# A change to a kernel

A Trainium2 kernel in raw Bass. Each change is traced through the code before it is run; then its result is given, and at the end why.

## The inputs

From the reference program:

~~~python
D_MODEL = 1024
BATCH = 1
SEQ = 512
DEPTH = 1
GLA_HEADS = 4
GLA_DK = 128
GLA_DV = 256
GLA_GATE_RANK = 16
GLA_TAU = 16.0
GLA_CHUNK = 64
NSA_HEADS = 8
NSA_GROUPS = 2
NSA_REP = NSA_HEADS // NSA_GROUPS
NSA_DH = 64
NSA_CMP_LEN = 32
NSA_CMP_STRIDE = 16
NSA_SLC_LEN = 64
NSA_N_SEL = 16
NSA_WINDOW = 512
NSA_Q_BLOCK = 128
D_FF = 2816
RMS_EPS = 1e-6
NEG = -1e30
GLA_QK_W = GLA_HEADS * GLA_DK
GLA_V_W = GLA_HEADS * GLA_DV
NSA_Q_W = NSA_HEADS * NSA_DH
NSA_KV_W = NSA_GROUPS * NSA_DH
NSA_GATE_W = NSA_HEADS * 3
IN_SPLITS = (GLA_QK_W, GLA_QK_W, GLA_V_W, GLA_V_W, GLA_GATE_RANK,
             NSA_Q_W, NSA_KV_W, NSA_KV_W, NSA_KV_W, NSA_KV_W, NSA_KV_W, NSA_KV_W,
             NSA_GATE_W, D_MODEL, D_MODEL)
IN_WIDTH = 4 * GLA_QK_W // 2 + 2 * GLA_V_W + GLA_GATE_RANK + NSA_Q_W + 6 * NSA_KV_W + NSA_GATE_W + 2 * D_MODEL
GRID_W = 64
D_MIX = D_MODEL
D_CONV = D_MIX // 2
D_ATTN = D_MIX - D_CONV
HEAD_DIM = 64
N_HEADS = D_ATTN // HEAD_DIM
CONV_WIDTH = 31
def setup_inputs(seed=0):
    out = dict(first_inputs(seed))
    for name, value in second_inputs(seed + 1).items():
        if name != "x":
            out[name + "_2"] = value
    return out
def setup_inputs(seed=0):
    import zlib
    import numpy as np
    out = dict(_drawn_inputs(seed))
    spreads = {}
    factors = {'nsa_cmp_pe_k': 8.0,
     'norm1_g_2': 8.0,
     'q_norm_g_2': 8.0,
     'k_norm_g_2': 8.0,
     'rpb_2': 8.0,
     'dw_bias_2': 20.001,
     'conv_ln_g_2': 29.197,
     'conv_ln_b_2': 31.276,
     'norm2_g_2': 5.865}
    for name, (base, spread) in spreads.items():
        noise = np.random.default_rng([zlib.crc32(name.encode()), seed]).standard_normal(out[name].shape)
        drawn = base * np.exp(spread * noise) if base else spread * noise
        out[name] = jnp.asarray(drawn.astype(out[name].dtype))
    for name, factor in factors.items():
        out[name] = (out[name] * factor).astype(out[name].dtype)
    return out
~~~

## The kernel

This version passes the check below. Parts that the changes do not touch are left out, as marked.

~~~python
from contextlib import ExitStack
import numpy as np
import concourse.bass as bass
from concourse import mybir
ALU = mybir.AluOpType
ACT = mybir.ActivationFunctionType
F32 = mybir.dt.float32
F32R = mybir.dt.float32r
I32 = mybir.dt.int32
AX = mybir.AxisListType
P = 128
S = 512
TT = S // P
D = 1024
KD = D // P
FF = 2816
KF = FF // P
EPS = 1e-6
NEG = -1e30
GH, DK, DV, RANK, TAU, CH = 4, 128, 256, 16, 16.0, 64
NCH = S // CH
NH, NG, DH = 8, 2, 64
NR = NH // NG
CL, CST = 32, 16
NCMP = (S - CL) // CST + 1
NCP = 32
GATE_ROW = 32
GW, GR, NAC = 64, 8, 16
NACH = 16
QC = 16
KC = 32
TAPS = 31
HP = TAPS // 2
# ... lines 34 to 41 stand in the diff
CB = 8
CW = CB * P
NBANK = 4
class Phase:
    def __init__(self, name, nt, k, c0, t0, b0):
        self.name, self.nt, self.k, self.c0, self.t0, self.b0 = name, nt, k, c0, t0, b0
# ... lines 48 to 51 left out
        self.nc4 = len(self.starts4)
# ... lines 53 to 58 left out
    def last_chunk(self, tile):
        return self.chunk_of(tile, self.k - 1)[0] + 1
# ... lines 61 to 67 left out
PH, NCHUNK, NTILE, NBLOCK = plan()
# ... lines 69 to 116 left out
def two_blocks_kernel(nc, A):
    with ExitStack() as ctx:
        def sb(name, shape, dt=F32, scope=ctx):
            return scope.enter_context(nc.sbuf_tensor(name, shape, dt))
        sems = {}
        def sem(name):
            if name not in sems:
                sems[name] = ctx.enter_context(nc.semaphore(name))
            return sems[name]
        xT = sb("xT", [P, KD, S])
# ... lines 127 to 129 left out
        aH = sb("aH", [P, KD, S], F32R)
        aL = sb("aL", [P, KD, S], F32R)
# ... lines 132 to 136 left out
        nr = sb("nr", [P, S])
# ... lines 138 to 140 left out
        pj = sb("pj", [P, 35, S], F32, sc1)
        kcT = sb("kcT", [P, NCP], F32, sc1)
        vcS = sb("vcS", [NG * NCP, P], F32, sc1)
# ... lines 144 to 146 left out
        hid = sb("hid", [P, 2, NCMP], F32, sc1)
        w2k = sb("w2k", [P, DH], F32, sc1)
        w2v = sb("w2v", [P, DH], F32, sc1)
        wa2 = sb("wa2", [RANK, GH * DK], F32, sc1)
# ... lines 151 to 155 left out
        xs = pj[:, 27:35, :].rearrange("p a s -> p (a s)").rearrange("p (t d) -> p t d", t=TT)
        with ExitStack() as gla:
            bT = sb("bT", [P, GH, S], F32, gla)
# ... lines 159 to 163 left out
            attnT = sb("attnT", [P, TT, P], F32, gla)
# ... lines 165 to 187 left out
        with ExitStack() as ffn:
            fH = sb("fH", [P, KF, S], F32R, ffn)
            fL = sb("fL", [P, KF, S], F32R, ffn)
            z2T = sb("z2T", [P, KD, S], F32, ffn)
        with ExitStack() as sc2:
# ... lines 193 to 196 left out
            bt = sb("bt", [P, NH, GR, BM], F32, sc2)
# ... lines 198 to 201 left out
            s2, p2 = sp2[:, 0:3], sp2[:, 3:6]
            vst = sp2[:, 0:TT]
            pT2 = sb("pT2", [P, 2, GR * KC], F32, sc2)
            nm2 = sb("nm2", [P, 16], F32, sc2)
# ... lines 206 to 213 stand in the diff
            return ct[:, at:at + w]
        def vec(name, i=0):
            return pv[:, PV_AT[name] + i:PV_AT[name] + i + 1]
        ident, ones = cst("ident"), cst("ones")
        biasg = [cst("bias0"), cst("bias1")]
        biasc = cst("biasc").rearrange("p (i g n) -> p i g n", g=NG, n=NCP)
        maskc = cst("maskc").rearrange("p (i g n) -> p i g n", g=NG, n=NCP)
        maskn = cst("maskn").rearrange("p (i c) -> p i c", c=KC)
        GROUPS = [(g, br, i) for g in range(NG) for br in range(2) for i in range(TT)]
        NST = len(GROUPS)
        NSQ = NST + 1
        STEPS2 = [(pp, hf, i) for pp in range(2) for hf in range(2) for i in range(TT)]
        NS2 = len(STEPS2)
# ... lines 227 to 232 stand in the diff
        MBANK = (1, 7)
# ... lines 234 to 240 stand in the diff
                sp.dma_start(raw[:, c_slot, :], A["w"][:, bass.ds(block0 * P, CW)])\
                    .then_inc(sem(f"w_landed{c_slot}"), 16)
            for p in PH.values():
                n4 = p.nt // 4
                if p.c0 == 0:
                    for j in range(4):
                        load(j % 2, j - 1 if j >= 2 else None, p.starts4[j])
                with sp.Fori(1 if p.c0 == 0 else 0, n4) as it:
                    for j in range(p.nc4):
                        load((p.c0 + j) % 2, it * p.nc4 + (p.c0 + j - 1), it * p.blocks4 + (p.b0 + p.starts4[j]))
# ... lines 251 to 260 stand in the diff
                pool.wait_ge(sem("w_hi"), n)
                pool.tensor_tensor(wL[:, c_slot, :], raw[:, c_slot, :], wH[:, c_slot, :].bitcast(F32),
                                   ALU.subtract).then_inc(sem("w_lo"), 1)
            def lows(c0, c1):
                with pool.Fori(0, (c1 - c0) // 2) as it:
                    for j in range(2):
                        low((c0 + j) % 2, it * 2 + (c0 + j + 1))
                if (c1 - c0) % 2:
                    low((c1 - 1) % 2, c1)
            def add_residual(name):
                for kt in range(KD):
                    pool.wait_ge(sem(name + "_mul"), kt + 1)
                    pool.tensor_tensor(xT[:, kt, :], xT[:, kt, :], tmp[:, kt % 2, :], ALU.add).then_inc(sem(name), 1)
# ... lines 274 to 298 left out
            pool.wait_ge(sem("gla_fin"), 2 * GH)
# ... lines 300 to 305 left out
            pool.memset(bt[:], 0.0).then_inc(sem("bt_zero"), 1)
# ... lines 307 to 321 left out
            pool.wait_ge(sem("bt_landed"), 16 * QC)
# ... lines 323 to 332 left out
        def _(act):
            act.dma_start(ct[:], A["ct"]).then_inc(sem("ct_landed"), 16)
            act.dma_start(pv[:], A["pv"]).then_inc(sem("pv_landed"), 16)
            act.dma_start(wa2[:], A["wa2"]).then_inc(sem("small_landed"), 16)
# ... lines 337 to 340 left out
            for name, dst in (("w2k", w2k), ("w2v", w2v)):
                for g in range(NG):
                    act.dma_start(dst[g * DH:(g + 1) * DH], A[name]).then_inc(sem("small_landed"), 16)
            act.preload_act_table_set("natural_log_exp_and_others")
            def high(c_slot, landed, used):
                act.wait_ge(sem(f"w_landed{c_slot}"), landed)
                if used is not None:
                    act.wait_ge(sem("chunk_done"), used)
                act.activation(wH[:, c_slot, :], raw[:, c_slot, :], ACT.Copy).then_inc(sem("w_hi"), 1)
            def ahead(p, j, it=0, last=False):
                if last and p.c0 + p.nc4 * (p.nt // 4 - 1) + j + 2 >= NCHUNK:
                    act.wait_ge(sem("chunk_done"), it * p.nc4 + (p.c0 + j + 1))
                    return
                s = (p.c0 + j) % 2
                n = (p.c0 + j) // 2 + 2
                act.wait_ge(sem(f"w_landed{s}"), it * (p.nc4 * 8) + 16 * n)
                act.wait_ge(sem("chunk_done"), it * p.nc4 + (p.c0 + j + 1))
                act.activation(wH[:, s, :], raw[:, s, :], ACT.Copy).then_inc(sem("w_hi"), 1)
            def ahead_beside(p, j, it, per):
                s = (p.c0 + j) % 2
                act.wait_ge(sem(f"w_landed{s}"), it * (per * 8) + 16 * ((p.c0 + j) // 2 + 2))
                act.wait_ge(sem("chunk_done"), it * per + (p.c0 + j + 1))
                act.activation(wH[:, s, :], raw[:, s, :], ACT.Copy).then_inc(sem("w_hi"), 1)
            def gemm(p, evict=None, mid=None):
                def body(it, tiles, base, last=False, mid=None):
                    q = 0
                    for t in range(tiles):
                        while q < p.last_chunk(t):
                            ahead(p, base * p.nc4 // 4 + q, it, last)
                            q += 1
                        if mid is not None and t == 1:
                            mid()
                        if evict is not None:
                            evict(it, base + t)
                n4 = p.nt // 4
                if mid is not None:
                    body(0, 4, 0, mid=mid)
                    with act.Fori(1, n4) as it:
                        body(it, 4, 0)
                elif p.name == PHASES[-1][0]:
                    with act.Fori(0, n4 - 1) as it:
                        body(it, 4, 0)
                    body(n4 - 1, 4, 0, True)
                else:
                    with act.Fori(0, n4) as it:
                        body(it, 4, 0)
                if p.nt % 4:
                    body(0, p.nt % 4, n4 * 4)
# ... lines 389 to 394 left out
            def rsqrt(n, rows=P, r=nr):
                act.wait_ge(sem("nx_ready"), n)
                act.activation(r[0:rows, :], nx[0:rows, :], ACT.Ln).then_inc(sem("ln_ready"), 1)
                act.wait_ge(sem("ln_ready"), n)
                act.activation(r[0:rows, :], r[0:rows, :], ACT.Exp, scale=-0.5).then_inc(sem("nr_ready"), 1)
            def high_of_x(use, gain, ready=None, norm=None):
                for kt in range(KD):
                    if ready is not None:
                        act.wait_ge(sem(ready), kt + 1)
                    act.activation(aH[:, kt, :], xT[:, kt, :], ACT.Copy, scale=vec(gain, kt))\
                        .then_inc(sem(use + "_hi"), 1)
                for kt in range(KD if norm is not None else 0):
                    square(norm * KD + kt, lambda: xT[:, kt, :])
            high(0, 16, None)
# ... lines 409 to 432 stand in the diff
                act.wait_ge(sem("gla_head"), h + 1)
                act.activation(qe[:], bh, ACT.Exp, scale=1 / TAU).then_inc(sem("gla_exp"), 1)
                act.activation(ke[:], bh, ACT.Exp, scale=-1 / TAU).then_inc(sem("gla_exp"), 1)
                act.activation(dec[:], bT[:, bass.ds(h, 1), CH - 1::CH], ACT.Exp, scale=1 / TAU)\
                    .then_inc(sem("gla_exp"), 1)
                act.activation(tmp[:], pj[:, bass.ds(h * 2 + GV, 2), :], ACT.Copy).then_inc(sem("gla_v"), 1)
# ... lines 439 to 452 left out
            act.wait_ge(sem("gla_head"), GH + 1)
            act.activation(pj[:, GRR:GRR + KD, :], pj[:, GRR:GRR + KD, :], ACT.Silu).then_inc(sem("r_silu"), 1)
            act.preload_act_table_set("natural_log_exp_and_others")
            act.activation(rs4, bT[:], ACT.Ln).then_inc(sem("gla_rs"), 1)
            act.wait_ge(sem("gla_rs"), 1)
            act.activation(rs4, rs4, ACT.Exp, scale=-0.5).then_inc(sem("gla_rs"), 1)
            with act.Fori(0, NR) as r:
# ... lines 460 to 476 left out
                act.activation(pj[:, bass.ds(r + NQ, 1), :], B[4][:].unsqueeze(1), ACT.Copy).then_inc(sem("nsa_out"), 1)
            act.wait_ge(sem("gla_fin"), 2 * GH)
            for kt in range(KD):
                act.activation(aH[:, kt, :], pj[:, GRR + kt, :], ACT.Copy).then_inc(sem("og_hi"), 1)
            def gate(dst, tiles):
                act.wait_ge(sem("bank_free"), NBANK + PH["mgn"].t0 + tiles)
                act.activation(dst, dst, ACT.Sigmoid).then_inc(sem("gates_mix"), 1)
            gate(sg, KD)
            def gate_and_split():
                gate(sgn, 2 * KD)
                for kt in range(KD // 2):
                    act.activation(onH[:, kt, :], pj[:, NQ + kt, :], ACT.Copy).then_inc(sem("on_hi"), 1)
            gemm(PH["pg"], mid=gate_and_split)
            def high_mix(it, t):
                act.wait_ge(sem("bank_free"), it * 4 + (NBANK + PH["pn"].t0 + t + 1))
# ... lines 492 to 494 left out
            def square_of(p, u, src):
                def after(it, t):
                    square(u * KD + t, lambda: src[:, bass.ds(it * 4 + t, 1), :].rearrange("p o s -> p (o s)"), it,
                           (sem("bank_free"), it * 4 + (NBANK + p.t0 + t + 1)))
# ... lines 499 to 528 left out
            rsqrt(4)
            high_of_x("h3", "g_norm1", "res2", 4)
            p = PH["in2"]
            for t in range(8):
                ahead(p, t)
                if t == 1:
                    rsqrt(5)
# ... lines 536 to 546 stand in the diff
                .then_inc(sem("conv_mul"), 1)
            def taps(it, t, n):
                for u in range(t, t + n):
                    act.wait_ge(sem("conv_add"), it * 6 + u)
                    act.sem_inc(sem("act_held"), 1)
                    act.activation(tmp[:, u % 2, :], up[:, 3, bass.ds(it * 6 + u, S)], ACT.Copy,
                                   scale=pv[:, bass.ds(it * 6 + (w + u), 1)]).then_inc(sem("conv_mul"), 1)
            with act.Fori(0, 4) as it:
                for j in range(2):
                    ahead_beside(p, 8 + j, it, 2)
                    taps(it, 1 + 3 * j, 3)
                    act.wait_ge(sem("bank_free"), it * 2 + (NBANK + p.t0 + 9 + j))
# ... lines 559 to 562 left out
            def spread_values(j):
                act.wait_ge(sem("bank_free"), NBANK + p.t0 + 17 + j)
                if j:
                    act.wait_ge(sem("na_VT"), j)
                for i in range(TT):
                    act.activation(vst[:, i, :].rearrange("p (r c) -> p r c", r=GR),
                                   pk[:, 16 + j, :].rearrange("p (r c) -> p r c", r=GR)[:, :, KEY_BASE[i]:KEY_BASE[i] + KC],
                                   ACT.Copy).then_inc(sem("na_vst"), 1)
            def values(j):
                act.wait_ge(sem("na_VT"), j + 1)
                for b in range(2):
                    act.activation(VS[:, 2 * b:2 * b + 2, :, j * P:(j + 1) * P],
# ... lines 575 to 580 stand in the diff
            taps(0, 29, 2)
            values(0)
            spread_values(1)
            ahead(p, 18)
            values(1)
            act.preload_act_table_set("natural_log_exp_and_others")
            rsqrt(6, NACH, ssum)
# ... lines 588 to 593 left out
            with act.Fori(0, 2) as it:
                def queries_keys(pp):
                    act.activation(q2[:, pp, :].rearrange("p (i r c) -> p i r c", i=TT, r=GR),
                                   pk[:, bass.ds(it * 2 + (pp + 8), 1), :].rearrange("p o (r i c) -> p (o i) r c", r=GR, i=TT),
                                   ACT.Copy, scale=DH ** -0.5).then_inc(sem("na_qk"), 1)
# ... lines 599 to 629 left out
            for j in range(4):
                act.wait_ge(sem("conv_silu"), j + 1)
                act.activation(aH[:, j, :], yT[:, j, :], ACT.Copy).then_inc(sem("conv_hi"), 1)
            n4 = 6 * KD + 4
            gemm(PH["out2c"], lambda it, t: square(n4 + t, lambda: xT[:, bass.ds(it * 4 + t, 1), :].rearrange("p o s -> p (o s)"), it,
                                                   (sem("bank_free"), it * 4 + (NBANK + PH["out2c"].t0 + t + 1))))
# ... lines 636 to 646 stand in the diff
                for t in range(tiles):
                    if mid is not None and t == 2:
                        mid()
                    pe.wait_ge(sem("bank_free"), it * 4 + (p.t0 + base + t + 1))
                    bank = B[(p.t0 + base + t) % NBANK]
                    for k in range(p.k):
                        q, b = p.chunk_of(t, k)
                        q += base * p.nc4 // 4
                        s = (p.c0 + q) % 2
                        if b == 0:
                            pe.wait_ge(sem("w_lo"), it * p.nc4 + (p.c0 + q + 1))
                        if first is not None and t == 0:
                            pe.wait_ge(sem(first), k + 1)
                        hi, lo = wH[:, s, b * P:(b + 1) * P], wL[:, s, b * P:(b + 1) * P]
                        pe.matmul(bank[:], hi, H[:, k, :], start=(k == 0), stop=False)
                        pe.matmul(bank[:], hi, L[:, k, :], start=False, stop=False)
                        mm = pe.matmul(bank[:], lo, H[:, k, :], start=False, stop=(k == p.k - 1))
                        if b == CB - 1 or k == p.k - 1 and p.k != CB // 2:
                            mm.then_inc(sem("chunk_done"), 1)
            def gemm(p, H=aH, L=aL, first=None, mid=None):
                n4 = p.nt // 4
                if first is not None:
                    tile_products(p, 0, 0, 4, H, L, first, mid)
                with pe.Fori(0 if first is None else 1, n4) as it:
                    tile_products(p, it, 0, 4, H, L)
                if p.nt % 4:
                    tile_products(p, 0, n4 * 4, p.nt % 4, H, L)
            def beside(p, it, per, banks, units, ago):
                for u in units:
# ... lines 676 to 678 left out
                    if k == 0:
                        pe.wait_ge(sem("bank_free"), it * per + (NBANK + p.t0 + t - ago))
                        pe.wait_ge(sem("w_lo"), it * per + (p.c0 + t + 1))
                    hi, lo = wH[:, s, k * P:(k + 1) * P], wL[:, s, k * P:(k + 1) * P]
                    pe.matmul(bank[:], hi, aH[:, k, :], start=(k == 0), stop=False)
                    pe.matmul(bank[:], hi, aL[:, k, :], start=False, stop=False)
                    mm = pe.matmul(bank[:], lo, aH[:, k, :], start=False, stop=(k == KD - 1))
                    if k == KD - 1:
                        mm.then_inc(sem("chunk_done"), 1)
            def total(used, bank):
# ... lines 689 to 708 stand in the diff
                for l in range(CL):
                    for g in range(NG):
                        r = slice(g * DH, (g + 1) * DH)
# ... lines 712 to 728 stand in the diff
                pe.wait_ge(sem("gla_head"), h + 1)
                pe.wait_ge(sem("gla_v"), h + 1)
                for t in range(TT):
                    for e in range(2):
                        mm = pe.transpose(B[t // 2][:, (t % 2) * DV + e * P:(t % 2) * DV + (e + 1) * P],
                                          tmp[:, e, t * P:(t + 1) * P], ident)
                mm.then_inc(sem("gla_vT"), 1)
                at = [0]
                def gate_products():
                    n = R_UNITS[at[0]]
                    first = sum(R_UNITS[:at[0]])
# ... lines 740 to 742 left out
                pe.wait_ge(sem("gla_qk"), h * 3 + 3)
# ... lines 744 to 775 left out
            pe.wait_ge(sem("gla_head"), GH + 1)
            kT = (pj[:, KST, :], pj[:, KWT, :])
            vv = (vsS, vwS)
            with pe.Fori(0, NR) as r:
# ... lines 780 to 792 left out
                for k in range(NSQ + 2):
                    if k < NST:
                        g, br, i = GROUPS[k]
                        row = slice(g * DH, (g + 1) * DH)
                        if k < NG:
                            pe.wait_ge(sem("cmp_read"), r * NG + k + 1)
# ... lines 799 to 840 left out
            pe.wait_ge(sem("bank_free"), NBANK + PH["pg"].t0)
# ... lines 842 to 881 left out
            pe.wait_ge(sem("spread_landed"), 16)
# ... lines 883 to 887 left out
            pe.wait_ge(sem("bank_free"), NBANK + PH["out2n"].t0)
# ... lines 889 to 933 left out
                pe.wait_ge(sem("ln_add"), 3)
                pe.matmul(B[4][:], ones, ssum[:], start=True, stop=True).then_inc(sem("sum_ready"), 1)
            tile_products(p, 0, 0, 4, aH[:, KD // 2:], aL[:, KD // 2:], None, total_channels)
            tile_products(p, 0, 4, 4, aH[:, KD // 2:], aL[:, KD // 2:], None, lambda: total(6 * KD + 4, B[5]))
# ... lines 938 to 951 stand in the diff
            def link(ins):
                chain[0] += 1
                ins.then_inc(sem("dve_link"), 1)
                dve.wait_ge(sem("dve_link"), chain[0])
            dve.memset(nr[:, 0:1], 0.0).then_inc(sem("bank_free"), NBANK)
# ... lines 957 to 969 left out
            def add_square(n, it=0):
                dve.wait_ge(sem("sq_ready"), it * 4 + (n + 1))
                dve.wait_ge(sem("sq_used"), it * 4 + n)
                dve.tensor_tensor(ssum[:], ssum[:], sq[:, n % 2, :], ALU.add).then_inc(sem("sq_used"), 1)
            def norm(sums, n, bank):
                dve.wait_ge(sem("sum_ready"), sums)
                dve.tensor_scalar(nx[:], bank[:], 1.0 / D, EPS, ALU.mult, ALU.add).then_inc(sem("nx_ready"), 1)
# ... lines 977 to 986 left out
            def evict(p, write, groups=None):
                def body(it, base, tiles):
                    for t in range(tiles):
                        dve.wait_ge(sem("chunk_done"), it * p.nc4 + (p.c0 + base * p.nc4 // 4 + p.last_chunk(t)))
                        write(it, base + t, B[(p.t0 + base + t) % NBANK])
                n4 = p.nt // 4 if groups is None else groups
                with dve.Fori(0, n4) as it:
                    body(it, 0, 4)
                if groups is None and p.nt % 4:
                    body(0, n4 * 4, p.nt % 4)
            def normed_to(dst):
                def write(it, t, bank):
                    dve.tensor_tensor(dst[:, bass.ds(it * 4 + t, 1), :], bank[:].unsqueeze(1), nr[:].unsqueeze(1), ALU.mult)\
                        .then_inc(sem("bank_free"), 1)
                return write
            def copy_and_square(dst, u):
                def write(it, t, bank):
                    dve.tensor_scalar(dst[:, bass.ds(it * 4 + t, 1), :], bank[:], 1.0, None, ALU.mult).then_inc(sem("bank_free"), 1)
                    add_square(u * KD + t, it)
                return write
# ... lines 1007 to 1013 stand in the diff
            clear_sum(0)
# ... lines 1015 to 1045 stand in the diff
                dve.wait_ge(sem("chunk_done"), it * per + (p.c0 + t + 1))
                dve.tensor_tensor(pj[:, bass.ds(it * per + (first + t), 1), :], bank[:].unsqueeze(1), nr[:].unsqueeze(1), ALU.mult)\
                    .then_inc(sem("bank_free"), 1)
            def gate_tile(h, t):
                beside(PH["r"], h, 2, t, B[3], GRR)
            with dve.Fori(0, GH) as h:
                bh = bT[:, bass.ds(h, 1), :].rearrange("p o (n c) -> p (o n) c", c=CH)
# ... lines 1053 to 1057 left out
                    .then_inc(sem("gla_qk"), 1)
                dve.tensor_tensor(ke[:], pj[:, bass.ds(h + GK, 1), :], ke[:], ALU.mult).then_inc(sem("gla_qk"), 1)
                dve.wait_ge(sem("gla_exp"), h * 4 + 4)
                dve.tensor_tensor(kd[:], pj[:, bass.ds(h + GK, 1), :], kd[:], ALU.mult).then_inc(sem("gla_qk"), 1)
# ... lines 1062 to 1076 left out
                dve.wait_ge(sem("gla_qk"), h * 3 + 3)
                dve.tensor_scalar(pj[:, bass.ds(h + GQ, 1), :], B[0][:].unsqueeze(1), vec("gla_g", 0), None, ALU.mult)
                dve.tensor_scalar(pj[:, bass.ds(h + GK, 1), :], B[1][:].unsqueeze(1), vec("gla_g", 1), None, ALU.mult).then_inc(sem("gla_raw"), 1)
# ... lines 1080 to 1083 left out
            dve.wait_ge(sem("gla_head"), GH + 1)
            dve.wait_ge(sem("gates_ready"), 1)
            gview = gates[:].rearrange("p i (g r b) -> p r b i g", g=NG, r=NR)
            with dve.Fori(0, NR) as r:
                for g in range(NG):
                    dve.wait_ge(sem("cmp_s"), r * NG + g + 1)
                    dve.tensor_tensor(scS[:, :, g, :], B[2 + g][:, 0:TT * NCP].rearrange("p (i n) -> p i n", n=NCP),
                                      biasc[:, :, g, :], ALU.add).then_inc(sem("cmp_read"), 1)
                for k in range(NSQ + 1):
# ... lines 1093 to 1102 left out
                    if k == 0:
                        dve.wait_ge(sem("cmp_read"), r * NG + NG)
# ... lines 1105 to 1108 left out
                    if k == 2:
                        dve.wait_ge(sem("cmp_exp"), r + 1)
                        dve.tensor_reduce(rsum[:, 2], scS[:], AX.X, ALU.add).then_inc(sem("cmp_dve"), 1)
# ... lines 1112 to 1145 left out
                dve.tensor_tensor(oav, oav, otv, ALU.add).then_inc(sem("nsa_dve"), 1)
# ... lines 1147 to 1150 left out
                dve.tensor_tensor(oav, oav, otv, ALU.add).then_inc(sem("nsa_acc"), 1)
                dve.wait_ge(sem("gla_fin"), 2 * GH)
# ... lines 1153 to 1155 left out
            def times_gate(it, t, bank):
                s_ = sg[:, bass.ds(it * 4 + t, 1), :]
                dve.tensor_tensor(s_, bank[:], s_, ALU.mult).then_inc(sem("bank_free"), 1)
# ... lines 1159 to 1164 left out
            def add_gated(it, t, bank):
                dve.wait_ge(sem("bank_free"), it * 4 + (NBANK + PH["pn"].t0 + t - 1))
# ... lines 1167 to 1170 left out
                dve.tensor_tensor(s_, s_, tmp[:, t % 2, :].unsqueeze(1), ALU.add).then_inc(sem("bank_free"), 1)
# ... lines 1172 to 1174 left out
            dve.wait_ge(sem("bank_free"), NBANK + PH["pn"].t0)
# ... lines 1176 to 1197 left out
                        dve.wait_ge(sem("chunk_done"), it * 4 + (p.c0 + 2 * j + 1))
                        dve.wait_ge(sem(tag + "_fL"), it * 2 + (j + 1))
                        dve.tensor_tensor(sq[:, j, :], B[(p.t0 + 2 * j) % NBANK][:], nr[:], ALU.mult)\
                            .then_inc(sem("bank_free"), 1)
                        dve.wait_ge(sem("bank_free"), it * 4 + (NBANK + p.t0 + 2 * j + 1))
                        dve.sem_inc(sem(tag + "_gate"), 1)
                        dve.wait_ge(sem("chunk_done"), it * 4 + (p.c0 + 2 * j + 2))
                        dve.tensor_tensor(tmp[:, j, :], B[(p.t0 + 2 * j + 1) % NBANK][:], nr[:], ALU.mult)\
                            .then_inc(sem("bank_free"), 1)
                        dve.wait_ge(sem("bank_free"), it * 4 + (NBANK + p.t0 + 2 * j + 2))
# ... lines 1208 to 1234 left out
            def taps(it, t0, n):
                for t in range(t0, t0 + n):
                    for j in range(3):
                        w = PV_AT["dw"] + j * TAPS
                        dve.wait_ge(sem("conv_step"), it * 18 + (3 * (t - 1) + j + 1))
                        dve.scalar_tensor_tensor(yT[:, j, :], up[:, j, bass.ds(it * 6 + t, S)],
                                                 pv[:, bass.ds(it * 6 + (w + t), 1)], yT[:, j, :],
                                                 ALU.mult, ALU.add).then_inc(sem("conv_step"), 1)
            p = PH["in2"]
            def out_of_psum(it, t, bank):
                dve.wait_ge(sem("chunk_done"), it * 2 + (p.c0 + t + 1))
                dve.tensor_tensor(pk[:, bass.ds(it * 2 + t, 1), :], bank[:].unsqueeze(1), nr[:].unsqueeze(1), ALU.mult)\
                    .then_inc(sem("bank_free"), 1)
            with dve.Fori(0, 2) as two:
                for j in range(4):
                    dve.wait_ge(sem("chunk_done"), two * 4 + (p.c0 + 8 + j + 1))
                    dve.tensor_tensor(pk[:, bass.ds(two * 4 + (8 + j), 1), :], B[(p.t0 + j) % NBANK][:].unsqueeze(1),
                                      nr[:].unsqueeze(1), ALU.mult).then_inc(sem("bank_free"), 1)
                    for t in range(1 + 3 * j, 4 + 3 * j):
                        for c in range(3):
                            w = PV_AT["dw"] + c * TAPS
                            dve.wait_ge(sem("conv_step"), two * 36 + (3 * (t - 1) + c + 1))
                            dve.scalar_tensor_tensor(yT[:, c, :], up[:, c, bass.ds(two * 12 + t, S)],
                                                     pv[:, bass.ds(two * 12 + (w + t), 1)], yT[:, c, :],
                                                     ALU.mult, ALU.add).then_inc(sem("conv_step"), 1)
# ... lines 1260 to 1263 left out
            dve.tensor_scalar(nx[0:NACH, :], B[4][0:NACH, :], 1.0 / DH, EPS, ALU.mult, ALU.add).then_inc(sem("nx_ready"), 1)
# ... lines 1265 to 1315 left out
            for j in range(1, 4):
                if j > 1:
                    dve.wait_ge(sem("ln_add"), j - 1)
                dve.tensor_tensor(ssum[:], yT[:, 0, :] if j == 1 else ssum[:], yT[:, j, :], ALU.add).then_inc(sem("ln_add"), 1)
            def add_to_x(it, t, bank):
                x_ = xT[:, bass.ds(it * 4 + t, 1), :]
                dve.tensor_tensor(x_, bank[:].unsqueeze(1), x_, ALU.add).then_inc(sem("bank_free"), 1)
# ... lines 1323 to 1326 left out
            def attention_part(t):
                dve.wait_ge(sem("chunk_done"), p.c0 + t // 2 + 1)
                dve.tensor_tensor(xT[:, t, :], B[(p.t0 + t) % NBANK][:], xT[:, t, :], ALU.add).then_inc(sem("bank_free"), 1)
# ... lines 1330 to 1343 left out
            dve.tensor_scalar(nx[:], B[5][:], 1.0 / S, EPS, ALU.mult, ALU.add).then_inc(sem("nx_ready"), 1)
            newton(7)
            dve.wait_ge(sem("ln_cen"), 4)
            for j in range(4):
                dve.tensor_tensor(yT[:, j, :], yT[:, j, :], nr[:], ALU.mult).then_inc(sem("conv_val"), 1)
# ... lines 1349 to 1351 left out
            clear_sum(7)
            dve.wait_ge(sem("bank_free"), NBANK + PH["out2c"].t0)
            evict(PH["out2c"], add_and_square)
            for kt in range(KD):
# ... lines 1356 to 1366 stand in the diff
    def blocks(w):
        k, n = w.shape[0] // P, w.shape[1] // P
        return w.reshape(k, P, n, P).transpose(1, 2, 0, 3).reshape(P, -1)
    w = f["w_in"]
    z = np.zeros((D, P), np.float32)
    gw = 3 * NH
    at = np.cumsum([0, GH * DK, GH * DK, GH * DV, GH * DV, RANK, NH * DH] + 6 * [NG * DH] + [gw, D, D])
    sec = [w[:, at[i]:at[i + 1]] for i in range(len(at) - 1)]
# ... lines 1375 to 1381 stand in the diff
    stream = np.concatenate(
        [blocks(a) for a in (in1, sec[13], sec[14], f["w_proj_gla"], pn, f["w_out"],
                             pairs(f["w_ffn_gate"], f["w_ffn_up"]), f["w_ffn_down"],
                             f["w_in_2"], f["w_out_2"][D // 2:], f["w_out_2"][:D // 2], pairs(f["w_gate_2"], f["w_up_2"]), f["w_down_2"])]
        + [np.zeros((P, CW), np.float32)], 1)
# ... lines 1387 to 1417 left out
~~~

## The check

Each version is built for the chip and then run in the instruction-level simulator with its race detector on. The run must end, and the outputs must be finite and agree with the reference within bounds. A version can fail by a data race, a semaphore race, a deadlock, NaN or inf, wrong values, a read of memory that it has not written, or a refusal by the build. The simulator fills memory that was never written with NaN and refuses most reads of bytes that still belong to an earlier tile.

## Change 1, to the kernel above

~~~diff
--- before.py
+++ after.py
@@ -34,8 +34,9 @@
 BM = 2 * KC - QC
 RB_R, RB_C = 2 * GR - 1, 2 * NAC - 1
 KEY_BASE = [min(max(QC * i - NAC // 2, 0), GW - KC) for i in range(4)]
-GV, GQ, GK, MISC, NQ = 0, 8, 12, 16, 17
-KCT, VCT, VST, VWT, KST, KWT, GRR = 21, 22, 23, 24, 25, 26, 27
+GV, GQ, GK, MISC = 0, 8, 12, 16
+KCT, VCT, VST, VWT, KST, KWT, NQ, GRR = 17, 18, 19, 20, 21, 22, 23, 27
+IN1_EARLY, IN1_FIRST = 12, 15
 PHASES = [("in1", GRR, KD), ("r", KD, KD), ("mgn", 2 * KD, KD), ("pg", KD, KD), ("pn", KD, KD // 2),
           ("out1", KD, KD), ("gu1", 2 * KF, KD), ("dn1", KD, KF),
           ("in2", 20, KD), ("out2n", KD, KD // 2), ("out2c", KD, KD // 2), ("gu2", 2 * KF, KD), ("dn2", KD, KF)]
@@ -206,8 +207,7 @@
             rs2 = sb("rs2", [P, 16], F32, sc2)
             spread = sb("spread", [NACH, NACH * DH], F32, sc2)
             o2 = nt_[:].rearrange("p (i d) -> p i d", i=TT)
-        with ExitStack() as last:
-            os_ = sb("os_", [P, TT, D], F32, last)
+        os_ = z2T[:].rearrange("p a s -> p (a s)").rearrange("p (t d) -> p t d", t=TT)
         B = [ctx.enter_context(nc.psum_tensor(f"bank{i}", [P, S], F32)) for i in range(8)]
         def cst(name):
             at, w = CT_AT[name]
@@ -227,6 +227,10 @@
         def upd_bank(c):
             half = (c // 2) % 2
             return (B[6], B[7], B[4], B[2])[2 * (c // 4) + c % 2][:, half * DV:(half + 1) * DV]
+        OUT_AFTER = [[t] + ([3 + t] if t else []) for t in range(4)] + [[KD - 1]]
+        OUT_ORDER = [kt for a in OUT_AFTER for kt in a]
+        OUT_BANK = {kt: 4 + n % 4 for n, kt in enumerate(OUT_ORDER)}
+        ALPHA_BANK = (4, 5, 4, 6)
         R_UNITS = (4, 4, 5, 3)
         M_START, M_STEP, M_END = 3, (2, 2, 1, 1), 5
         M_OUT = (3, 9, 14)
@@ -234,7 +238,8 @@
         block = ctx.enter_context(nc.Block())
         @block.sync
         def _(sp):
-            sp.dma_start(xs, A["x"].rearrange("(t p) d -> p t d", p=P)).then_inc(sem("x_landed"), 16)
+            for t in range(TT):
+                sp.dma_start(xs[:, t, :], A["x"][t * P:(t + 1) * P, :]).then_inc(sem(f"x_landed{t}"), 16)
             def load(c_slot, c_wait, block0):
                 if c_wait is not None:
                     sp.wait_ge(sem("w_lo"), c_wait)
@@ -251,10 +256,11 @@
                 for j in range(p.nt % 4):
                     c = n4 * 4 + j
                     load((p.c0 + c) % 2, p.c0 + c - 1, p.b0 + c * CB)
-            sp.wait_ge(sem("out_even"), KD // 2)
-            sp.wait_ge(sem("out_odd"), KD // 2)
-            sp.dma_start(A["out"].rearrange("(t p) d -> p t d", p=P), os_[:]).then_inc(sem("stored"), 16)
-            sp.wait_ge(sem("stored"), 16)
+            for kt in OUT_ORDER:
+                sp.wait_ge(sem("out_odd" if kt % 2 else "out_even"), kt // 2 + 1)
+                c = slice(kt * P, (kt + 1) * P)
+                sp.dma_start(A["out"].rearrange("(t p) d -> p t d", p=P)[:, :, c], os_[:, :, c]).then_inc(sem("stored"), 16)
+            sp.wait_ge(sem("stored"), 16 * KD)
         @block.gpsimd
         def _(pool):
             def low(c_slot, n):
@@ -409,24 +415,44 @@
             high(1, 16, None)
             act.wait_ge(sem("pv_landed"), 16)
             high_of_x("h1", "g_mix_pre", "xT_ready", 0)
-            gemm(PH["in1"], mid=lambda: rsqrt(1))
+            def group(p, base, tiles=4):
+                for q in range(tiles * p.nc4 // 4):
+                    ahead(p, base * p.nc4 // 4 + q)
+            p = PH["in1"]
+            ahead(p, 0)
+            ahead(p, 1)
+            rsqrt(1)
+            ahead(p, 2)
+            ahead(p, 3)
+            with act.Fori(1, 3) as it:
+                for j in range(4):
+                    ahead(p, j, it)
             act.wait_ge(sem("gate_T"), 1)
             act.activation(gates[:], B[6][:].rearrange("p (t c) -> p t c", t=TT)[:, :, GATE_ROW:GATE_ROW + 3 * NH],
                            ACT.Sigmoid).then_inc(sem("gates_ready"), 1)
+            group(p, 12)
             act.wait_ge(sem("cmp_hid"), 1)
             for i in range(2):
                 act.activation(hid[:, i, :], B[7][:, i * 64:i * 64 + NCMP], ACT.Silu).then_inc(sem("hid_ready"), 1)
             act.preload_act_table_set("natural_log_exp_and_others")
-            act.wait_ge(sem("alpha_z"), GH)
-            for h in range(GH):
+            def log_gate(h):
+                act.wait_ge(sem("alpha_z"), h + 1)
                 if h >= 2:
                     act.wait_ge(sem("b_ready"), h - 1)
                 lnb = tmp[:, h % 2, :]
-                act.activation(lnb, B[h][:], ACT.Abs, bias=vec("b_alpha", h)).then_inc(sem("la_act"), 1)
+                act.activation(lnb, B[ALPHA_BANK[h]][:], ACT.Abs, bias=vec("b_alpha", h)).then_inc(sem("la_act"), 1)
                 act.wait_ge(sem("la_act"), 3 * h + 1)
                 act.activation(lnb, lnb, ACT.Exp, scale=-1.0).then_inc(sem("la_act"), 1)
                 act.wait_ge(sem("la_act"), 3 * h + 2)
                 act.activation(lnb, lnb, ACT.Ln, bias=1.0).then_inc(sem("la_act"), 1)
+            log_gate(0)
+            log_gate(1)
+            group(p, 16)
+            group(p, 20)
+            log_gate(2)
+            log_gate(3)
+            group(p, 24, 3)
+            act.wait_ge(sem("bank_free"), NBANK + PH["r"].t0)
             act.wait_ge(sem("b_ready"), GH)
             with act.Fori(0, GH) as h:
                 bh = bT[:, bass.ds(h, 1), :]
@@ -536,11 +562,6 @@
             act.wait_ge(sem("bank_free"), NBANK + p.t0 + 8)
             for j in range(4):
                 act.activation(pk[:, 4 + j, :], pk[:, 4 + j, :], ACT.Sigmoid).then_inc(sem("glu_sig"), 1)
-            act.wait_ge(sem("bt_zero"), 1)
-            for c in range(QC):
-                act.dma_start(bt[c::QC, :, :, c + 1:c + 1 + RB_C].rearrange("p h r c -> p (h r) c"), A["rpb"])\
-                    .then_inc(sem("bt_landed"), 16)
-            act.dma_start(spread[:], A["spread"]).then_inc(sem("spread_landed"), 16)
             w = PV_AT["dw"] + 3 * TAPS
             act.wait_ge(sem("conv_in"), 4)
             act.activation(yT[:, 3, :], up[:, 3, 0:S], ACT.Identity, scale=pv[:, w:w + 1], bias=vec("dw_bias", 3))\
@@ -575,6 +596,11 @@
                                    B[6 + b][:].rearrange("p (i v d) -> p i v d", i=2, v=2), ACT.Copy).then_inc(sem("na_VS"), 1)
             ahead(p, 16)
             taps(0, 25, 2)
+            act.wait_ge(sem("bt_zero"), 1)
+            for c in range(QC):
+                act.dma_start(bt[c::QC, :, :, c + 1:c + 1 + RB_C].rearrange("p h r c -> p (h r) c"), A["rpb"])\
+                    .then_inc(sem("bt_landed"), 16)
+            act.dma_start(spread[:], A["spread"]).then_inc(sem("spread_landed"), 16)
             ahead(p, 17)
             taps(0, 27, 2)
             spread_values(0)
@@ -636,11 +662,21 @@
             act.preload_act_table_set("natural_log_exp_and_others")
             high_of_x("h4", "g_norm2")
             swiglu(PH["gu2"], "ff2", 8)
-            gemm(PH["dn2"])
-            for kt in range(0, KD, 2):
-                act.wait_ge(sem("outT"), kt + 1)
-                act.activation(os_[:, :, kt * P:(kt + 1) * P], B[4 + kt % 4][:].rearrange("p (t d) -> p t d", t=TT), ACT.Copy)\
-                    .then_inc(sem("out_even"), 1)
+            p = PH["dn2"]
+            def token_major(kts):
+                for kt in kts:
+                    if kt % 2 == 0:
+                        act.wait_ge(sem("outT"), OUT_ORDER.index(kt) + 1)
+                        act.activation(os_[:, :, kt * P:(kt + 1) * P], B[OUT_BANK[kt]][:].rearrange("p (t d) -> p t d", t=TT),
+                                       ACT.Copy).then_inc(sem("out_even"), 1)
+            with act.Fori(0, 1) as it:
+                for j in range(p.nc4):
+                    ahead(p, j, it)
+            for t in range(4):
+                for q in range(3):
+                    ahead(p, 3 * t + q, 1, True)
+                token_major(OUT_AFTER[t])
+            token_major(OUT_AFTER[4])
         @block.tensor
         def _(pe):
             def tile_products(p, it, base, tiles, H, L, first=None, mid=None):
@@ -689,20 +725,24 @@
                 pe.wait_ge(sem("sq_used"), used)
                 pe.matmul(bank[:], ones, ssum[:], start=True, stop=True).then_inc(sem("sum_ready"), 1)
             pe.wait_ge(sem("ct_landed"), 16)
-            pe.wait_ge(sem("x_landed"), 16)
-            for kt in range(KD):
-                if kt >= 4:
-                    pe.wait_ge(sem("xT_ready"), kt - 3)
-                for t in range(TT):
-                    mm = pe.transpose(B[4 + kt % 4][:, t * P:(t + 1) * P], xs[:, t, kt * P:(kt + 1) * P], ident)
-                mm.then_inc(sem("xT_psum"), 1)
-            pe.wait_ge(sem("xT_ready"), KD)
-            gemm(PH["in1"], first="h1_lo", mid=lambda: total(KD, B[4]))
-            pe.wait_ge(sem("bank_free"), NBANK + PH["r"].t0)
+            for t in range(TT):
+                pe.wait_ge(sem(f"x_landed{t}"), 16)
+                for kt in range(KD):
+                    mm = pe.transpose(B[kt][:, t * P:(t + 1) * P], xs[:, t, kt * P:(kt + 1) * P], ident)
+                    if t == TT - 1:
+                        mm.then_inc(sem("xT_psum"), 1)
+            p = PH["in1"]
+            def group(g, tiles=4, **kw):
+                tile_products(p, 0, 4 * g, tiles, aH, aL, **kw)
+            group(0, first="h1_lo", mid=lambda: total(KD, B[4]))
+            with pe.Fori(1, 3) as it:
+                tile_products(p, it, 0, 4, aH, aL)
+            pe.wait_ge(sem("bank_free"), NBANK + p.t0 + 8)
             for tile, bank, name in ((VST, B[4], "v_T"), (VWT, B[5], "v_T"), (MISC, B[6], "gate_T")):
                 for t in range(TT):
                     mm = pe.transpose(bank[:, t * P:(t + 1) * P], pj[:, tile, t * P:(t + 1) * P], ident)
                 mm.then_inc(sem(name), 1)
+            group(3)
             pe.wait_ge(sem("small_landed"), 16 * 9)
             pe.wait_ge(sem("kin_ready"), 4)
             for i, w1 in enumerate((w1k, w1v)):
@@ -712,17 +752,27 @@
                         mm = pe.matmul(B[7][r, i * 64:i * 64 + NCMP], w1[r, l, :], kin[i][r, l, :],
                                        start=(l == 0), stop=(l == CL - 1))
             mm.then_inc(sem("cmp_hid"), 1)
-            for h in range(GH):
-                pe.matmul(B[h][:], wa2[:, h * DK:(h + 1) * DK], pj[0:RANK, MISC, :], start=True, stop=True)\
+            def log_gate(h):
+                pe.matmul(B[ALPHA_BANK[h]][:], wa2[:, h * DK:(h + 1) * DK], pj[0:RANK, MISC, :], start=True, stop=True)\
                     .then_inc(sem("alpha_z"), 1)
+            pe.wait_ge(sem("v_S"), 2)
+            log_gate(0)
+            log_gate(1)
+            group(4)
             pe.wait_ge(sem("hid_ready"), 2)
-            pe.wait_ge(sem("v_S"), 2)
+            pe.wait_ge(sem("gates_ready"), 1)
+            pe.wait_ge(sem("b_ready"), 2)
             for g in range(NG):
                 r = slice(g * DH, (g + 1) * DH)
-                pe.matmul(B[4][r, 0:NCMP], w2k[r, :], hid[r, 0, :], start=True, stop=True)
-                mm = pe.matmul(B[5 + g][0:NCMP, 0:DH], hid[r, 1, :], w2v[r, :], start=True, stop=True)
+                pe.matmul(B[6][r, 0:NCMP], w2k[r, :], hid[r, 0, :], start=True, stop=True)
+                mm = pe.matmul(B[(7, 5)[g]][0:NCMP, 0:DH], hid[r, 1, :], w2v[r, :], start=True, stop=True)
             mm.then_inc(sem("cmp_kv"), 1)
+            group(5)
+            log_gate(2)
             pe.wait_ge(sem("cmp_out"), 1 + NG)
+            log_gate(3)
+            group(6, 3)
+            pe.wait_ge(sem("bank_free"), NBANK + PH["r"].t0)
             pe.wait_ge(sem("b_ready"), GH)
             pe.wait_ge(sem("attn_zero"), 1)
             with pe.Fori(0, GH) as h:
@@ -938,14 +988,23 @@
             gemm(PH["out2c"], first="conv_lo")
             gemm(PH["gu2"], first="h4_lo", mid=lambda: total(7 * KD + 4, B[4]))
             pe.wait_ge(sem("ff2_fL"), KF + 2)
-            gemm(PH["dn2"], fH, fL)
-            for kt in range(KD):
-                pe.wait_ge(sem("bank_free"), NBANK + PH["dn2"].t0 + kt + 1)
-                if kt >= 4:
-                    pe.wait_ge(sem("out_odd" if kt % 2 else "out_even"), kt // 2 - 1)
-                for t in range(TT):
-                    mm = pe.transpose(B[4 + kt % 4][:, t * P:(t + 1) * P], xT[:, kt, t * P:(t + 1) * P], ident)
-                mm.then_inc(sem("outT"), 1)
+            p = PH["dn2"]
+            with pe.Fori(0, 1) as it:
+                tile_products(p, it, 0, 4, fH, fL)
+            def token_major(kts):
+                for kt in kts:
+                    n = OUT_ORDER.index(kt)
+                    pe.wait_ge(sem("bank_free"), NBANK + p.t0 + kt + 1)
+                    if n >= 4:
+                        before = OUT_ORDER[n - 4]
+                        pe.wait_ge(sem("out_odd" if before % 2 else "out_even"), before // 2 + 1)
+                    for t in range(TT):
+                        mm = pe.transpose(B[OUT_BANK[kt]][:, t * P:(t + 1) * P], xT[:, kt, t * P:(t + 1) * P], ident)
+                    mm.then_inc(sem("outT"), 1)
+            for t in range(4):
+                tile_products(p, 0, 4 + t, 1, fH, fL)
+                token_major(OUT_AFTER[t])
+            token_major(OUT_AFTER[4])
         @block.vector
         def _(dve):
             chain = [0]
@@ -1007,7 +1066,7 @@
             dve.wait_ge(sem("pv_landed"), 16)
             for kt in range(KD):
                 dve.wait_ge(sem("xT_psum"), kt + 1)
-                dve.tensor_copy(xT[:, kt, :], B[4 + kt % 4][:]).then_inc(sem("xT_ready"), 1)
+                dve.tensor_copy(xT[:, kt, :], B[kt][:]).then_inc(sem("xT_ready"), 1)
                 if kt:
                     low_of_x("h1", "g_mix_pre", kt - 1)
             low_of_x("h1", "g_mix_pre", KD - 1)
@@ -1015,31 +1074,52 @@
             for kt in range(KD):
                 add_square(kt)
             norm(1, 1, B[4])
-            evict(PH["in1"], normed_to(pj))
-            dve.wait_ge(sem("bank_free"), NBANK + PH["r"].t0)
+            p = PH["in1"]
+            def group(g, tiles=4):
+                for t in range(4 * g, 4 * g + tiles):
+                    dve.wait_ge(sem("chunk_done"), p.c0 + t + 1)
+                    slot = t + IN1_FIRST if t < IN1_EARLY else t - IN1_EARLY
+                    dve.tensor_tensor(pj[:, slot, :], B[(p.t0 + t) % NBANK][:], nr[:], ALU.mult)\
+                        .then_inc(sem("bank_free"), 1)
+            with dve.Fori(0, 2) as it:
+                for t in range(4):
+                    dve.wait_ge(sem("chunk_done"), it * 4 + (p.c0 + t + 1))
+                    dve.tensor_tensor(pj[:, bass.ds(it * 4 + (IN1_FIRST + t), 1), :], B[(p.t0 + t) % NBANK][:].unsqueeze(1),
+                                      nr[:].unsqueeze(1), ALU.mult).then_inc(sem("bank_free"), 1)
+            dve.wait_ge(sem("bank_free"), NBANK + p.t0 + 8)
             for i, (tile, pe_name) in enumerate(((KCT, "pe_k"), (VCT, "pe_v"))):
                 for a in range(CL // CST):
                     src = pj[:, tile, a * CST:a * CST + NCMP * CST].rearrange("p (n b) -> p b n", b=CST)
                     pos = pv[:, PV_AT[pe_name] + a * CST:PV_AT[pe_name] + (a + 1) * CST].unsqueeze(2)\
                         .to_broadcast([P, CST, NCMP])
                     dve.tensor_tensor(kin[i][:, a * CST:(a + 1) * CST, :], src, pos, ALU.add).then_inc(sem("kin_ready"), 1)
+            group(2)
             dve.wait_ge(sem("v_T"), 2)
             dve.tensor_copy(vsS[:], B[4][:].rearrange("p (t c) -> p t c", t=TT)).then_inc(sem("v_S"), 1)
             dve.tensor_copy(vwS[:], B[5][:].rearrange("p (t c) -> p t c", t=TT)).then_inc(sem("v_S"), 1)
-            dve.wait_ge(sem("cmp_kv"), 1)
-            link(dve.memset(kcT[:], 0.0))
-            link(dve.memset(vcS[:], 0.0))
-            dve.tensor_copy(kcT[:, 0:NCMP], B[4][:, 0:NCMP]).then_inc(sem("cmp_out"), 1)
-            for g in range(NG):
-                dve.tensor_copy(vcS[g * NCP:g * NCP + NCMP, g * DH:(g + 1) * DH], B[5 + g][0:NCMP, 0:DH])\
-                    .then_inc(sem("cmp_out"), 1)
-            dve.memset(attnT[:], 0.0).then_inc(sem("attn_zero"), 1)
-            for h in range(GH):
+            group(3)
+            def log_gate(h):
                 dve.wait_ge(sem("la_act"), 3 * h + 3)
-                link(dve.tensor_scalar(bT[:, h, :], B[h][:], vec("b_alpha", h), 0.0, ALU.add, ALU.min))
+                link(dve.tensor_scalar(bT[:, h, :], B[ALPHA_BANK[h]][:], vec("b_alpha", h), 0.0, ALU.add, ALU.min))
                 link(dve.tensor_tensor(bT[:, h, :], bT[:, h, :], tmp[:, h % 2, :], ALU.subtract))
                 dve.tensor_tensor_scan(bT[:, h, :], cst("reset"), bT[:, h, :], 0.0, ALU.mult, ALU.add)\
                     .then_inc(sem("b_ready"), 1)
+            log_gate(0)
+            log_gate(1)
+            dve.memset(attnT[:], 0.0).then_inc(sem("attn_zero"), 1)
+            group(4)
+            link(dve.memset(kcT[:], 0.0))
+            link(dve.memset(vcS[:], 0.0))
+            dve.wait_ge(sem("cmp_kv"), 1)
+            dve.tensor_copy(kcT[:, 0:NCMP], B[6][:, 0:NCMP]).then_inc(sem("cmp_out"), 1)
+            for g in range(NG):
+                dve.tensor_copy(vcS[g * NCP:g * NCP + NCMP, g * DH:(g + 1) * DH], B[(7, 5)[g]][0:NCMP, 0:DH])\
+                    .then_inc(sem("cmp_out"), 1)
+            group(5)
+            log_gate(2)
+            log_gate(3)
+            group(6, 3)
+            dve.wait_ge(sem("bank_free"), NBANK + PH["r"].t0)
             dve.wait_ge(sem("b_ready"), GH)
             dve.wait_ge(sem("attn_zero"), 1)
             def beside(p, it, per, t, bank, first):
@@ -1356,11 +1436,19 @@
                 low_of_x("h4", "g_norm2", kt)
             norm(8, 8, B[4])
             swiglu(PH["gu2"], "ff2")
-            evict(PH["dn2"], add_to_x)
-            for kt in range(1, KD, 2):
-                dve.wait_ge(sem("outT"), kt + 1)
-                dve.tensor_copy(os_[:, :, kt * P:(kt + 1) * P], B[4 + kt % 4][:].rearrange("p (t d) -> p t d", t=TT))\
-                    .then_inc(sem("out_odd"), 1)
+            p = PH["dn2"]
+            def token_major(kts):
+                for kt in kts:
+                    if kt % 2:
+                        dve.wait_ge(sem("outT"), OUT_ORDER.index(kt) + 1)
+                        dve.tensor_copy(os_[:, :, kt * P:(kt + 1) * P], B[OUT_BANK[kt]][:].rearrange("p (t d) -> p t d", t=TT))\
+                            .then_inc(sem("out_odd"), 1)
+            for t in range(KD):
+                dve.wait_ge(sem("chunk_done"), p.c0 + (t // 4) * p.nc4 + p.last_chunk(t % 4))
+                dve.tensor_tensor(xT[:, t, :], B[(p.t0 + t) % NBANK][:], xT[:, t, :], ALU.add).then_inc(sem("bank_free"), 1)
+                if t >= 4:
+                    token_major(OUT_AFTER[t - 4])
+            token_major(OUT_AFTER[4])
 def lay_out(inputs):
     f = {k: np.asarray(v) for k, v in inputs.items()}
     f = {k: (v[0] if k != "x" else v[0]) for k, v in f.items()}
@@ -1375,7 +1463,8 @@
     misc = np.concatenate([sec[4], z[:, :GATE_ROW - RANK], sec[12], z[:, :P - GATE_ROW - gw]], 1)
     nq = sec[5].reshape(D, NG, NR, DH).transpose(0, 2, 1, 3).reshape(D, NH * DH)
     k_c, v_c, k_s, v_s, k_w, v_w = sec[6:12]
-    in1 = np.concatenate([sec[2], sec[0], sec[1], misc, nq, k_c, v_c, v_s, v_w, k_s, k_w, sec[3]], 1)
+    in1 = np.concatenate([sec[2], sec[0], sec[1], misc, k_c, v_c, v_s, v_w, k_s, k_w, nq], 1)
+    in1 = np.concatenate([in1[:, IN1_FIRST * P:], in1[:, :IN1_FIRST * P], sec[3]], 1)
     pn = f["w_proj_nsa"].reshape(NG, NR, DH, D).transpose(1, 0, 2, 3).reshape(NH * DH, D)
     def pairs(g, u):
         return np.stack([g.reshape(D, KF, P), u.reshape(D, KF, P)], 2).reshape(D, 2 * FF)
~~~

### Trace

1. Hunks in order.
- Constants: `NQ` 17→23, `KCT..KWT` 21..26→17..22, plus `IN1_EARLY`=12 and `IN1_FIRST`=15.
- `os_` becomes a view of `z2T`.
- New tables `OUT_AFTER`, `OUT_ORDER`, `OUT_BANK`, `ALPHA_BANK`.
- sync: four `x_landed{t}` loads, and the output stored in eight column pieces on `stored`.
- scalar: `in1` unrolled in groups with gates, hid and log gates between them; the `bt`/`spread` DMAs move later; the `dn2` tail interleaves copies.
- tensor: x transposes into B[0..7], `in1` grouped, cmp products in B[6], B[7], B[5], alpha in B[4], B[5], B[4], B[6], `dn2` tail interleaved.
- vector: the matching copies, evictions and log gates.
- `lay_out`: the `in1` columns are rotated.

2. Weight order. Before rotation the tiles are v 0-7, q 8-11, k 12-15, misc 16, k_c 17, v_c 18, v_s 19, v_w 20, k_s 21, k_w 22, nq 23-26, which match the names. Rotated, stream tiles 0..11 are slots 15..26 and tiles 12..26 are slots 0..14. The vector code uses `t + IN1_FIRST if t < IN1_EARLY else t - IN1_EARLY`: tile 0→15, 11→26, 12→0, 26→14. The `Fori(0, 2)` gives slots 15..22. `sec[3]` is still appended after 27 tiles. x sits in slots 27..34 and is untouched by `in1`.

3. x transposes. Bank kt receives four column blocks, and `xT_psum` counts only at t=3, in kt order. The vector copy of B[kt] waits kt+1, after the last write to that bank. Could `in1` tile 0 overwrite B[0] before the copy, now that `wait_ge(xT_ready, KD)` is gone and `bank_free` starts at 4? Its k=0 product waits `h1_lo`≥1. On the vector queue that low part is issued after copies 0 and 1, and it subtracts the high part, for which scalar waited `xT_ready`≥1. The wait inside `low_of_x` is in left-out lines. Tile 1 (B[1]) follows `h1_lo`≥8, hence all eight copies. B[4] in `total` comes later still.

4. Early transposes. PE waits `bank_free`≥12: eight tiles evicted, slots 15..22, covering MISC, VST, VWT. B[4] was read by `norm(1, 1, B[4])` before any eviction on the same queue. The vector `kin` reads also wait 12 and need slots 17, 18. Both are satisfied.

5. Counts in groups. PE `tile_products(p, 0, 12, 4)` waits `bank_free` 13..16 and `w_lo` 13..16. Scalar `ahead(p, 12)` uses slot 0, n=8, `w_landed0`≥128, `chunk_done`≥13; the loop form at it=3, j=0 gives 96+32=128, the same. Aheads total 4+8+4+4+4+3=27, as many as `in1` tiles.

6. Does the interleaving form a cycle?
- Chunk 14 needs `ahead(12)`, which follows `gate_T`; PE issues that before group 3.
- Scalar then waits `cmp_hid`. PE reaches it after group 3, whose last chunk 15 needs only `ahead(13)`.
- PE waits `v_S`≥2, which vector gives after group(2), then issues alpha 0 and 1. Vector group(3) needs `chunk_done` up to 16, already given.
- PE group(4) chunks 18, 19 need `ahead(16)`, `ahead(17)`, after scalar log gates 0 and 1, which need only `alpha_z` 2.
- The cmp products wait `hid_ready` 2, `gates_ready` 1, `b_ready` 2. Vector gives `b_ready` 2 before its group(4).
- Vector waits `cmp_kv` after group(4); PE signals it before group(5).
- Scalar log_gate(2) follows `ahead(23)`, `chunk_done`≥24, given by PE group(5). PE log_gate(3) waits `cmp_out` 3, which vector gives before its group(5).
- Chunk 26 needs `ahead(24)`, after `alpha_z` 4, issued before group 6.
No cycle appears.

7. PSUM reuse here. Alpha 0/1 in B[4], B[5] follow `v_S` 2. The kv products use B[6] (read by the gate sigmoid, closed by `gates_ready`), B[7] (read by silu, closed by `hid_ready`) and B[5] (read by scalar then vector, closed by `b_ready` 2). Alpha 2 reuses B[4] under the same `b_ready` 2. Alpha 3 in B[6] follows `cmp_out`. Scalar reads each alpha bank before the vector engine, which waits `la_act` 3h+3. `tmp[:, h % 2, :]` at h=2 waits `b_ready` 1.

8. Could the earlier `bT` and `attnT` writes hit bytes still used by `kin` or `w1k`, if they alias? Vector's log_gate(0) depends on `alpha_z`, which PE signals after the `cmp_hid` products; the Trainium skill's tensor engine page says matmuls complete in program order. The `kcT` and `vcS` memsets keep their `link` waits before the partial copies.

9. The `bt` DMAs now follow `taps(0, 25, 2)`. They still wait `bt_zero`. Pool waits `bt_landed` at line 323, PE waits `spread_landed` at 882. A cycle would need pool to wait there before the conv additions or lows scalar needs first. Lines 307-321 are left out, so this stays open, with no fault shown.

10. `dn2` indexing. `chunk_done` is incremented at b=7 or at the tile's end, so 22 blocks make 3 chunks per tile and `nc4`=12. `base*nc4//4` for base 4..7 gives 12, 15, 18, 21. Scalar uses `3 * t + q` with it=1: the same chunks. Vector uses `(t // 4) * 12 + last_chunk(t % 4)`, also consistent.

11. Output order. `OUT_ORDER`=[0,1,4,2,5,3,6,7] with banks 4,5,6,7,4,5,6,7. The even copies finish in order 0,4,2,6, yet waits use kt//2+1. Is a copy overtaken? PE for kt=5 waits even≥1 (kt 0 copied). kt=3 waits odd≥1 (kt 1). kt=6 follows 4: even≥3, so 0,4,2 are done, stronger than needed. kt=7 follows 2: even≥2, met after only 0 and 4, which alone would be too weak for B[7]. PE has already waited even≥3 for kt=6, so B[7] has been read. On sync, kt=4 waits even≥3, then kt=2 waits 2 with 3 already seen; kt=5 waits odd≥3, then kt=3 waits 2. Every piece is written before its DMA.

12. Progress of the tail. Scalar's `outT` 1 is given after tile 4. Vector evicts tile 5 before waiting `outT` 2. kt=4 needs tile 4 evicted; kt=6 needs tile 6 evicted and kt=2 copied, which scalar does at t=2. kt=7 needs tile 7 evicted, which vector does before its `outT` waits for kt=3 and kt=7. It runs through.

13. `os_` has 4×1024 floats, `z2T` 8×512: equal. PE still reads `fH`/`fL` during `dn2`; `z2T` is a separate tensor of the same scope, so there is no overlap. Printed block-2 code evicts `dn2` straight into `xT`. `stored` is waited only at its full 128.

14. Weighing: no printed line gives a fault. The riskiest new access is the transpose of kt=7 into B[7], closed by the even≥3 wait taken for kt=6. What remains is the hidden pool order around `bt_landed` and hidden aliases of `pj`. The forecast is a pass.

Verdict before the run: it passes the check (chance of passing: 86 in 100).

### Result

The version passed the check.

## Why change 1 passed

A near version failed with a data race:

~~~text
RaceCondition: Single-core race (core 0)
READ(pj) without proper synchronization with prior op WRITE(pj) which is DVE instruction #79, but this READ is only synchronized with DVE instructions through #78.
Prior Instruction I-7753 : DVE TensorTensor wait:S[chunk_done]>=25 out=[dt.float32@pj_set+6144:[[17920, 128], [1, 512]]] in=[dt.float32@bank0_set:[[512, 128], [1, 512]], dt.float32@nr_set:[[512, 128], [1, 512]]] op=AluOpType.mult  update:S[bank_free]++1
Current Instruction I-7792 : DVE TensorTensor out=[dt.float32@ke_set:[[512, 128], [1, 512]]] in=[dt.float32@pj_set:R[DVE_tmp_7799][[17920, 128], [1, 512]], dt.float32@ke_set:[[512, 128], [1, 512]]] op=AluOpType.mult  update:S[gla_qk]++1
~~~

From that version to this one:

~~~diff
--- before.py
+++ after.py
@@ -208,6 +208,5 @@
             spread = sb("spread", [NACH, NACH * DH], F32, sc2)
             o2 = nt_[:].rearrange("p (i d) -> p i d", i=TT)
-        with ExitStack() as last:
-            os_ = sb("os_", [P, TT, D], F32, last)
+        os_ = z2T[:].rearrange("p a s -> p (a s)").rearrange("p (t d) -> p t d", t=TT)
         B = [ctx.enter_context(nc.psum_tensor(f"bank{i}", [P, S], F32)) for i in range(8)]
         def cst(name):
@@ -454,4 +453,5 @@
             log_gate(3)
             group(p, 24, 3)
+            act.wait_ge(sem("bank_free"), NBANK + PH["r"].t0)
             act.wait_ge(sem("b_ready"), GH)
             with act.Fori(0, GH) as h:
@@ -1120,4 +1120,5 @@
             log_gate(3)
             group(6, 3)
+            dve.wait_ge(sem("bank_free"), NBANK + PH["r"].t0)
             dve.wait_ge(sem("b_ready"), GH)
             dve.wait_ge(sem("attn_zero"), 1)
~~~

The easiest place to break is the hand-over from `in1` to the head loop on the vector queue. `group(6, 3)` writes tiles 24, 25 and 26 into `pj` slots 12, 13 and 14, since `slot = t - IN1_EARLY`. The loop then reads slot `h + GK`, which is 12 at h=0. The following `b_ready` wait cannot cover these writes, because all four increments are issued in `log_gate`, before `group(6, 3)`.

The line that holds it is `dve.wait_ge(sem("bank_free"), NBANK + PH["r"].t0)`. With 27 tiles and a start of 4 it asks for 31, the value reached only when all three last writes are complete.

The near version lacks that line. The diff also adds the same wait on the scalar queue and makes `os_` a view of `z2T`; the message names neither. Its message names the writer with `chunk_done>=25` (t=24), output `pj_set+6144` (12 × 512, slot 12) and `bank0`. The reader is the `ke` product, known to be ordered only through #78. The message shows the rule for these two instructions: being on one queue does not by itself order the read after the write. The Trainium skill's vector engine page agrees that the drain does not make a same-engine read-after-write safe. It also reports that one intervening op removed the stale read in its test, so harm on a chip in the near version is unclear and not run.

The trace in hindsight. The forecast was right, but no step decided it by the critical wait. The trace never follows `group(6, 3)` into the head loop's reads of slots 12 to 14. Step 14's "riskiest new access is the transpose of kt=7" misplaces the risk: the `ke` read of slot 12 broke in the near run, and the `bank_free`≥31 wait closes it.

Step 9: "`bt_landed` at line 323" is off, since the left-out block starts at 323 and the wait stands just before it, at 322.

The counts recomputed in steps 5, 10, 11 and 12 hold, including 27 aheads and banks 4,5,6,7,4,5,6,7. Step 3's low-part waits, step 9's pool order and step 10's chunk split rested on left-out lines. The pass settles the doubts about pool order and aliases of `pj` for the simulator only.

To carry over. When one eviction loop is split into groups interleaved with other vector work, check that the last group's writes have a completion wait before the same engine reads them. A semaphore whose last increment precedes that group does not cover it.
